# A change to a kernel

A Trainium2 kernel in raw Bass. Each change is traced through the code before it is run; then its result is given, and at the end why.

## The inputs

From the reference program:

~~~python
D_MODEL = 1024
BATCH = 1
SEQ = 256
DEPTH = 1
DEC_BATCH = 8
DEC_SEQ = 8
PAST_LEN = 1024
PAGE_SIZE = 128
HEAD_DIM = 64
N_FOX_HEADS = 8
N_MOBA_HEADS = 8
FOX_WIDTH = N_FOX_HEADS * HEAD_DIM
MOBA_WIDTH = N_MOBA_HEADS * HEAD_DIM
IN_WIDTH = 3 * FOX_WIDTH + N_FOX_HEADS + 3 * MOBA_WIDTH
FOX_QBLOCK = 128
MOBA_BLOCK = 256
MOBA_TOPK = 3
MOBA_QCHUNK = 16
T5_BUCKETS = 32
T5_MAX_DIST = 128
N_GROUPS = 4
EXPERTS_PER_GROUP = 8
N_EXPERTS = N_GROUPS * EXPERTS_PER_GROUP
TOPK_IN_GROUP = 2
D_EXPERT = D_MODEL // 4
MOE_ROW_BLOCK = 128
RMS_EPS = 1e-6
kernel_name = 'hymba_fox_moba_hmoe_decode_step'
~~~

The reference program's inputs, by name, type and shape:

~~~text
x_prompt: float32 [1, 256, 1024]
x_sample: float32 [8, 8, 1024]
cache_fox_k: float32 [1, 80, 128, 8, 64]
cache_fox_v: float32 [1, 80, 128, 8, 64]
cache_fox_logf: float32 [1, 80, 128, 8]
cache_moba_k: float32 [1, 80, 128, 8, 64]
cache_moba_v: float32 [1, 80, 128, 8, 64]
page_table: int32 [8, 8]
c_prompt: float32 [1, 1024]
c_sample: float32 [8, 1024]
w_ada: float32 [1, 1024, 6144]
b_ada: float32 [1, 6144]
g_attn: float32 [1, 1024]
w_in: float32 [1, 1024, 3080]
b_forget: float32 [1, 8]
g_out_fox: float32 [1, 512]
g_out_moba: float32 [1, 512]
t5_bias: float32 [32, 8]
w_out: float32 [1, 1024, 1024]
g_ffn: float32 [1, 1024]
w_router_group: float32 [1, 1024, 4]
b_router_group: float32 [1, 4]
w_router_expert: float32 [1, 1024, 32]
b_router_expert: float32 [1, 32]
w1: float32 [1, 32, 1024, 256]
w3: float32 [1, 32, 1024, 256]
w2: float32 [1, 32, 256, 1024]
g_final: float32 [1024]
~~~

## The kernel

This version passes the check below. Parts that the changes do not touch are left out, as marked.

~~~python
from contextlib import ExitStack
import numpy as np
import concourse.bass as bass
from concourse import mybir
F32 = mybir.dt.float32
I32 = mybir.dt.int32
U32 = mybir.dt.uint32
ALU = mybir.AluOpType
ACT = mybir.ActivationFunctionType
AX = mybir.AxisListType
P = 128
D = 1024
KC = D // P
NP = 256
NB = 8
NQ = 8
NS = NB * NQ
# ... lines 18 to 21 left out
W = H * HD
PC = W // P
# ... lines 24 to 50 left out
WROW = 384 + NQ + FWD
def make_constants():
# ... lines 53 to 58 left out
    put("ones", 1.0)
# ... lines 60 to 65 left out
    j, q = np.arange(P)[:, None], np.arange(NS)[None, :]
    put("own_mask", np.where((j // NQ == q // NQ) & (j <= q), 0.0, NEG))
    put("neg_prefix", np.where((j // NQ == q // NQ) & (j <= q), -1.0, 0.0))
# ... lines 69 to 82 left out
def make_sequence_onehot():
    seq = np.concatenate([np.zeros(NP, int), 1 + np.arange(NS) // NQ])
    return (np.arange(NSEQ)[:, None] == seq[None, :]).astype(np.float32)
def trunk_kernel(nc, ins, outs):
# ... lines 87 to 92 left out
    scr_f = nc.dram_tensor("scr_f", (H, NP), F32).ap()
    scr_w = nc.dram_tensor("scr_w", (H, P, WROW), F32).ap()
    scr_y = nc.dram_tensor("scr_y", ((NE + MAXOV) * BLK, D), F32).ap()
    with ExitStack() as ctx:
# ... lines 97 to 115 left out
        oT = hT
        cst = sb("cst", [P, NCONST])
        def const(name, rows=P):
            a, b = CONST[name]
            return cst[0:rows, a:b] if a < NCONST else early[0:rows, a - NCONST:b - NCONST]
        ident, ones = const("ident"), const("ones")
# ... lines 122 to 143 left out
        o_nat = region(512, P)
        k_out = region(10240, 6 * W).rearrange("p (g t n) -> p g t n", g=2, t=3)
        fox_tab = region(10240, H * NP).rearrange("p (h t) -> p h t", h=H)
        pr_s = region(12288, 2 * 384).rearrange("p (a n) -> p a n", a=2)
        pr_pt = region(13056, 2 * 384).rearrange("p (a n) -> p a n", a=2)
        moba_tab = region(14336, H * NP).rearrange("p (h t) -> p h t", h=H)
        s_tile = region(14336, 512)
        p_tile = region(14912, 2 * 576).rearrange("p (a n) -> p a n", a=2)
# ... lines 152 to 180 left out
        y_b3 = [region(3072, D), region(4096, D), region(17408, D)]
        small = sb("small", [P, 640])
        c_sig = small[:, 480:480 + KC * NSEQ]
        silu_cT = small[:, 560:560 + KC * NSEQ].rearrange("p (k s) -> p k s", k=KC)
        gt_sum = small[:, 0:128]
        eq4 = small[:, 128:384]
        mx_a = region(16064, 256)
        mx_b = sb("mx_b", [P, P])
        mx_col = sb("mx_col", [64, 1])
# ... lines 190 to 198 stand in the diff
        lg = small[:, 0:108].rearrange("p (t n) -> p t n", t=3)
        rt = sb("rt", [P, 254])
        g8 = rt[:, 0:24].rearrange("p (t n) -> p t n", t=3)
        gm8 = rt[:, 24:48].rearrange("p (t n) -> p t n", t=3)
        e8 = rt[:, 48:72].rearrange("p (t n) -> p t n", t=3)
        em8 = rt[:, 72:96].rearrange("p (t n) -> p t n", t=3)
        gidf = rt[:, 96:120].rearrange("p (t n) -> p t n", t=3)
        eidf = rt[:, 120:144].rearrange("p (t n) -> p t n", t=3)
        goh = rt[:, 144:156].rearrange("p (t n) -> p t n", t=3)
# ... lines 208 to 218 left out
        sel_e = small[:, 108:204].rearrange("p (t n) -> p t n", t=3)
        A = mx_a[:, 0:192].rearrange("p (a t n) -> p a t n", a=2, t=3)
        Asum = small[:, 204:300].rearrange("p (t n) -> p t n", t=3)
        rank = small[:, 300:396].rearrange("p (t n) -> p t n", t=3)
        tmp3 = small[:, 396:492].rearrange("p (t n) -> p t n", t=3)
        place_m = small[:, 492:588].rearrange("p (t n) -> p t n", t=3)
        cnt = p_half[:, 0:32]
        start = p_half[:, 32:64]
        extra = p_half[:, 64:96]
        ovb = p_half[:, 96:128]
        base64 = p_half[:, 128:160]
        ov_off = p_half[:, 160:192]
        ones32 = p_half[:, 192:224]
# ... lines 232 to 244 left out
        ps = [ctx.enter_context(nc.psum_tensor(f"ps{i}", [P, 512], F32)) for i in range(8)]
        ring_in = [sem(f"ring_in{i}") for i in range(RS)]
        pages_v_in = [sem(f"pages_v_in{i}") for i in range(RS)]
        ring_free = [sem(f"ring_free{i}") for i in range(RS)]
        exp_in = [sem(f"exp_in{i}") for i in range(ES)]
        exp_free = [sem(f"exp_free{i}") for i in range(ES)]
        table_in, cst_in, c_in, par_in, x_in, small_in = [sem(n) for n in (
            "table_in", "cst_in", "c_in", "par_in", "x_in", "small_in")]
        y_in = [sem(f"y_in{t}") for t in range(3)]
        names = """fin_x fin_scaled v_row page_no page_in c_exp ada_half ada_mm ada_row mod_tp head_tp head_ev x_tp
            x_ev_a x_ev_v sq_done ssq_done var_done sqrt_done mod_ev h_done fg_mm fg_v fg_a proj_mm proj_a
# ... lines 256 to 263 stand in the diff
        S = {n: sem(n) for n in names}
        block = ctx.enter_context(nc.Block())
        class Unit:
            def __init__(self, c, turn=None):
                self.c, self.turn = c, turn
                self.u = c if turn is None else turn * 6 + c
                self.b = c // 2 if turn is None else turn * 3 + c // 2
                self.g = self.par = c % 2
                self.slot = c % RS
            def step(self, n):
                return Unit(self.c + n, self.turn)
            def count(self, fox, moba):
                v = (self.c // 2) * (fox + moba) + (self.c % 2) * fox
                return v if self.turn is None else self.turn * 3 * (fox + moba) + v
            def times(self, n, more=0):
                return self.u * n + more
            def in_slot(self, more):
                n = self.c // RS + more
                return n if self.turn is None else self.turn * 2 + n
        NU = 2 * NB
# ... lines 284 to 300 left out
        def key_loads(u):
            n = 16 * (WLOADS[u.slot] + PAGES * (u.c // RS + 1))
            return n if u.turn is None else u.turn * (2 * 16 * PAGES) + n
# ... lines 304 to 307 left out
        def _(sp):
# ... lines 309 to 331 left out
            def pages_of(u):
                return [sp.value_load(table[0:1, bass.ds(u.b * PAGES + a, 1)], min_val=0, max_val=n_phys - 1)
                        for a in range(PAGES)]
            def load_keys(u, first, pages):
# ... lines 336 to 338 left out
                else:
                    sp.wait_ge(S["kt_ready"], u.times(2, -4))
                for a, page in enumerate(pages):
                    sp.dma_start(kd[:, a, :], cache_k[u.g][0, bass.ds(page, 1)].rearrange("r t h d -> (r t) (h d)")
                                 ).then_inc(ring_in[u.slot], 16)
            pages = pages_of(Unit(0))
            load_keys(Unit(0), True, pages)
            load_keys(Unit(1), True, pages)
            load_keys(Unit(2), True, pages_of(Unit(2)))
            with sp.Fori(0, 2) as turn:
                pages = pages_of(Unit(2, turn))
                for j in range(0, 6, 2):
                    u = Unit(2 + j, turn)
                    load_keys(u.step(1), False, pages)
                    pages = pages_of(u.step(2))
                    load_keys(u.step(2), False, pages)
            pages = pages_of(Unit(14))
            load_keys(Unit(15), False, pages)
# ... lines 357 to 367 left out
            def expert_at(w, e, pat):
                return w[0, bass.ds(e, 1)].rearrange(pat, p=P)
# ... lines 370 to 379 left out
            with sp.If(nov > 0):
                with sp.Fori(0, nov) as i:
                    e = sp.value_load(ov_i[0:1, bass.ds(i + MAXOV, 1)], min_val=0, max_val=NE - 1)
# ... lines 383 to 387 left out
        def _(pool):
# ... lines 389 to 398 left out
            pool.indirect_dma_start(logf_pages, None, cache_fox_logf[0].rearrange("r t h -> r (t h)"),
                                    bass.IndirectOffsetOnAxis(page_no[:, 0:1], 0)).then_inc(S["logf_in"], 16)
# ... lines 401 to 418 left out
            def load_values(u):
                pool.wait_ge(ring_free[u.slot], u.in_slot(3))
                vd = slot[u.slot][:, 4096:].rearrange("p (q t n) -> p q t n", q=2, t=4)
                rows = cache_v[u.g][0].rearrange("r t h d -> (r t) (h d)")
# ... lines 423 to 435 left out
            pool.wait_ge(S["wo_done"], 1)
# ... lines 437 to 440 left out
            def block_columns(e, par, first=False):
                r = pool.value_load(start_i[0:1, bass.ds(e, 1)], min_val=0, max_val=ASSIGN)
                if not first:
                    pool.wait_ge(S["h_mm"], e - 1)
                nc.gpsimd.tensor_copy(h_cur[:, par], h_sort[:, :, bass.ds(r, BLK)]).then_inc(S["hx"], 1)
# ... lines 446 to 450 left out
            for par in range(2):
                pool.wait_ge(S[f"y_dma{par}"], 32 * NE // 2)
            nov = pool.value_load(nov_i[0:1, 0:1], min_val=0, max_val=MAXOV)
            with pool.If(nov > 0):
                with pool.Fori(0, nov) as i:
                    r = pool.value_load(ov_i[0:1, bass.ds(i, 1)], min_val=0, max_val=ASSIGN)
                    nc.gpsimd.tensor_copy(h_cur[:, 0], h_sort[:, :, bass.ds(r, BLK)]).then_inc(S["ov_hx"], 1)
                    pool.wait_ge(S["y_dma0"], i * 32 + 32 * (NE // 2 + 1))
            for t, (_, n) in enumerate(TILES):
                for a, y in enumerate((y_a[0:n, t, :], y_b3[t][0:n, :])):
                    pool.indirect_dma_start(y, None, scr_y,
                                            bass.IndirectOffsetOnAxis(posu[0:n, 3 * a + t:3 * a + t + 1], 0)
                                            ).then_inc(y_in[t], 16)
        @block.scalar
        def _(act):
            act.dma_start(x_tok[:, 0:2, :], x_prompt[0].rearrange("(t p) d -> p t d", p=P)).then_inc(x_in, 16)
            act.dma_start(x_tok[0:NS, 2, :], x_sample.rearrange("b i d -> (b i) d")).then_inc(x_in, 16)
# ... lines 468 to 472 left out
            nc.scalar.activation(c_sig, ps[4][:, 0:KC * NSEQ], ACT.Exp, scale=-1.0).then_inc(S["c_exp"], 1)
# ... lines 474 to 487 left out
            for k in range(0, KC, 2):
                act.wait_ge(S["x_tp"], k + 1)
                nc.scalar.copy(xT[:, k, :], ps[k % 4][:, 0:NT]).then_inc(S["x_ev_a"], 1)
# ... lines 491 to 495 left out
            def ada_evac(r):
                act.wait_ge(*ada_full(r))
                nc.scalar.copy(ada_row[r // 4 > 0][:, r % 2, :], ps[6 + r % 2][0:NSEQ, :]).then_inc(S["ada_row"], 1)
# ... lines 499 to 504 left out
            nc.scalar.activation(work[0:H, 16000:16000 + NT], work[0:H, 15500:15500 + NT], ACT.Exp, scale=-1.0
# ... lines 506 to 509 left out
            for r in range(0, 22, 2):
                act.wait_ge(S["proj_mm"], r + 1)
                dst, src, scale = proj_evac(r)
                nc.scalar.activation(dst, src, ACT.Copy, scale=scale).then_inc(S["proj_a"], 1)
            act.wait_ge(S["proj_a"], 11)
            act.wait_ge(S["proj_v"], 11)
            for r in range(2):
                for e in range(2):
                    src = qkT[64 * r + 32 * e:64 * r + 32 * e + 32, 0:4, NP:NT] \
                        .rearrange("p c (b i) -> p b c i", b=NB)
                    for tb in range(4):
                        last = nc.scalar.copy(q_rep[32 * tb:32 * tb + 32, 0, :, r::2, e, :], src)
            last.then_inc(S["qrep_a"], 1)
            for g, (kp, ks_, vp, vs) in enumerate(((o_fk_p, o_fk_s, o_fv_p, o_fv_s),
# ... lines 524 to 528 left out
                act.dma_start(vs[0].rearrange("b i h d -> (b i) (h d)"), v_tok[0:NS, g, 2, :]
# ... lines 530 to 534 left out
                act.dma_start(ks_[0].rearrange("b i h d -> (b i) (h d)"), k_out[0:NS, g, 2, :]
# ... lines 536 to 538 left out
            act.dma_start(o_fl_s[0].rearrange("b i h -> (b i) h"), lft[0:NS, 2, :]).then_inc(S["out_dma"], 16)
            act.wait_ge(S["f_ready"], 2)
            act.dma_start(scr_f, work[0:H, 15500:15500 + NP]).then_inc(S["f_dma"], 16)
# ... lines 542 to 550 left out
            def shifted(offset, n, width):
                return bass.AP(scr_w.tensor, offset, [[WROW - 1, n], [P * WROW, H], [1, width]])
            act.dma_start(moba_tab, shifted(P - 1, P, NP)
# ... lines 554 to 556 left out
            for t in range(4):
                act.dma_start(ft[96:128, 1, :, t, :], shifted(384 + NQ + P - 32 * t, 32, NQ)
                              ).then_inc(S["own_dma"], 16)
            for b in range(NB):
                act.dma_start(own[NQ * b:NQ * b + NQ, 1, :, NQ * b:NQ * b + NQ],
                              shifted(384 + NQ, NQ, NQ)
# ... lines 563 to 565 left out
            def prompt_turned(n):
                act.wait_ge(S["pr_tp"], n + 1)
                nc.scalar.copy(pr_pt[:, n % 2, :], ps[2 + n % 2][:, 0:384]).then_inc(S["pr_pt"], 1)
# ... lines 569 to 573 left out
                                         bias=pr_m[:, n % 3, j:j + 1], accum_out=pr_l[:, n % 3, j:j + 1]
                                         ).then_inc(S["pr_exp"], 1)
                if n >= 2:
                    prompt_turned(n - 2)
            for n in (14, 15):
                prompt_turned(n)
            def copy_scores(u):
                act.wait_ge(S["scores"], u.times(1, 1))
                nc.scalar.copy(s_nat, ps[0][:, :]).then_inc(S["s_copied"], 1)
            def unit_exp(u):
# ... lines 584 to 591 stand in the diff
            qr = q_rep.rearrange("p g b h e i -> p g b (h e) i")
            def unit_query(u):
                for tb in range(4):
                    last = nc.scalar.copy(
                        q_cur[32 * tb:32 * tb + 32, u.g, :, 8 * tb:8 * tb + 8],
                        qr[32 * tb:32 * tb + 32, u.g, bass.ds(u.b, 1), :, :].rearrange("p o c i -> p (o c) i"))
                last.then_inc(S["qcur"], 1)
            for c in range(2):
                unit_query(Unit(c))
            copy_scores(Unit(0))
            for c in range(2):
                copy_scores(Unit(c + 1))
                unit_query(Unit(c + 2))
                unit_exp(Unit(c))
                if c:
                    copy_output(Unit(0))
            with act.Fori(0, 2) as turn:
                for j in range(6):
# ... lines 610 to 623 stand in the diff
                nc.scalar.activation(sq[:, k, :], oT[:, k, :], ACT.Square).then_inc(S["osq"], 1)
            for g in range(2):
                act.wait_ge(S["var_done"], 2 + g)
                nc.scalar.activation(mr[g], mr[g], ACT.Sqrt).then_inc(S["sqrt_done"], 1)
            for k in range(KC):
                act.wait_ge(S["wo_done"], k + 1)
                nc.scalar.activation(sq[:, k, :], xT[:, k, :], ACT.Square).then_inc(S["sq2"], 1)
            act.wait_ge(S["var_done"], 4)
            nc.scalar.activation(rstd[:], rstd[:], ACT.Sqrt).then_inc(S["sqrt_done"], 1)
            act.dma_start(seq_oh, seq_onehot).then_inc(S["seq_in"], 16)
            for k in range(KC):
                act.wait_ge(S["h2_normed"], k + 1)
                a, b = [modT[:, m * KC + k, 0:1] for m in (MOD_SCALE2, MOD_SHIFT2)]
                nc.scalar.activation(hT[:, k, 0:NP], hT[:, k, 0:NP], ACT.Identity, scale=a, bias=b
                                     ).then_inc(S["h2_prompt"], 1)
            for r in range(12):
                act.wait_ge(S["htok_tp"], r + 1)
                dst, src = tok_evac(r)
                nc.scalar.copy(dst, src).then_inc(S["htok_ev"], 1)
# ... lines 643 to 647 left out
            for hf in range(2):
                nc.scalar.copy(g2_row[:, 512 * hf:512 * hf + 512], ps[6 + hf][0:NSEQ, :]).then_inc(S["g2_ev"], 1)
            def gate_rows(r):
# ... lines 651 to 653 left out
                nc.scalar.copy(g_tok[0:n, t, 512 * hf:512 * hf + 512], ps[4 + r % 2][0:n, :]).then_inc(S["gt_ev"], 1)
            for r in range(3):
                gate_rows(r)
            for k in range(KC):
                act.wait_ge(S["sort_mm"], k + 1)
                nc.scalar.copy(h_sort[:, k, 0:512], ps[2 * (k % 2)][:, 0:512])
                nc.scalar.copy(h_sort[:, k, 512:ASSIGN], ps[2 * (k % 2) + 1][:, 0:ASSIGN - 512]
# ... lines 661 to 667 left out
            def block_exp(e, par, hidden_full, done):
                act.wait_ge(hidden_full, e + 1)
                nc.scalar.activation(e_sig[:, par, :], ps[par][:, 0:P], ACT.Exp, scale=-1.0).then_inc(done, 1)
            def block_turned(e, par):
                act.wait_ge(S["hid_tp"], e + 1)
                nc.scalar.copy(hid_t[:, par, :, :], ps[6][:, 0:P].rearrange("p (f t) -> p f t", f=FC)
                               ).then_inc(S["hid_t"], 1)
            def block_y_act(par, before, k, used):
                act.wait_ge(exp_free[k], used)
                if before is not None:
                    act.wait_ge(S[f"y_dma{par}"], before * 32)
                nc.scalar.copy(y_st[0:BLK, par, :], ps[2 + par][0:BLK, :]).then_inc(S["y_ev_a"], 1)
            def store_block(e, par):
                act.wait_ge(S["y_ev_a"], e + 1)
                act.wait_ge(S["y_ev_v"], e + 1)
                for hf in range(2):
                    act.dma_start(scr_y[bass.ds(e * BLK, BLK), 512 * hf:512 * hf + 512],
                                  y_st[BLK * hf:BLK * hf + BLK, par, :]).then_inc(S[f"y_dma{par}"], 16)
# ... lines 686 to 703 left out
            with act.If(nov > 0):
                with act.Fori(0, nov) as i:
# ... lines 706 to 709 left out
                    nc.scalar.copy(y_st[0:BLK, 0, :], ps[2][0:BLK, :]).then_inc(S["y_ev_a"], 1)
                    store_block(i + NE, 0)
            def final_scale(t):
                n = TILES[t][1]
                act.wait_ge(y_in[t], 32)
                nc.scalar.activation(y_a[0:n, t, :], y_a[0:n, t, :], ACT.Copy, scale=wt[0:n, 0, t:t + 1]
                                     ).then_inc(S["fin_scaled"], 1)
            def final_root(t):
# ... lines 718 to 723 left out
                nc.scalar.activation(ss, ss, ACT.Sqrt, scale=1.0 / D, bias=eps_col[0:n, :]).then_inc(S["fin_sqrt"], 1)
# ... lines 725 to 736 left out
            act.dma_start(y_sample.rearrange("b i d -> (b i) d"), x_tok2[0:NS, 2, :]).then_inc(S["fin_out"], 16)
        @block.vector
        def _(v):
            chain = [0]
            def link(ins):
                chain[0] += 1
                ins.then_inc(S["vl"], 1)
                v.wait_ge(S["vl"], chain[0])
# ... lines 745 to 748 left out
            for a in range(4):
                rows = slice(32 * a, 32 * a + 32)
                ts(v_row[rows, :], tables[rows, :].rearrange("p (g a) -> p g a", a=4)[:, :, a], float(PAGE),
                   const("lane")[rows, :], ALU.mult, ALU.add).then_inc(S["v_row"], 1)
            v.wait_ge(S["c_exp"], 1)
            link(ts(c_sig, c_sig, 1.0, None, ALU.add))
            link(nc.vector.reciprocal(c_sig, c_sig))
# ... lines 756 to 772 left out
            def modulate_sample(x, m_scale, m_shift):
                sv = x[:, :, NP:].rearrange("p k (b i) -> p k b i", b=NB)
                a = modT[:, m_scale * KC:(m_scale + 1) * KC, :]
                s = modT[:, m_shift * KC:(m_shift + 1) * KC, :]
                link(tt(sv, sv, a[:, :, 1:].unsqueeze(3).broadcast_to([P, KC, NB, NQ]), ALU.mult))
                return tt(sv, sv, s[:, :, 1:].unsqueeze(3).broadcast_to([P, KC, NB, NQ]), ALU.add)
# ... lines 779 to 800 left out
            for k in range(KC):
                a, b = [modT[:, m * KC + k, 0:1] for m in (MOD_SCALE1, MOD_SHIFT1)]
                ts(hT[:, k, 0:NP], hT[:, k, 0:NP], a, b, ALU.mult, ALU.add).then_inc(S["h_done"], 1)
# ... lines 804 to 808 left out
            def proj_round(r):
                v.wait_ge(S["proj_mm"], r + 1)
                dst, src, scale = proj_evac(r)
                ts(dst, src, scale, None, ALU.mult).then_inc(S["proj_v"], 1)
# ... lines 813 to 818 left out
            f_cum = work[0:H, 15500:15500 + NP]
            nc.vector.tensor_tensor_scan(f_cum[:, 0:P], const("ones", H), lfT[:, 0:P], 0.0, ALU.mult, ALU.add
                                         ).then_inc(S["f_ready"], 1)
            v.wait_ge(S["f_ready"], 1)
            nc.vector.tensor_tensor_scan(f_cum[:, P:NP], const("ones", H), lfT[:, P:NP], f_cum[:, P - 1:P],
# ... lines 824 to 828 left out
            nc.vector.tensor_copy(bias_rows[:, 384 + NQ:], ps[5][0:H, REV:REV + FWD]).then_inc(S["t5_ev"], 1)
# ... lines 830 to 833 left out
            nc.vector.tensor_copy(lft[0:NS, 2, :], ps[6][0:NS, 2 * H:3 * H]).then_inc(S["lf_ev"], 1)
# ... lines 835 to 842 left out
            tv = small[:, 0:128].rearrange("p (c h) -> p c h", c=16)
# ... lines 844 to 847 left out
            link(nc.vector.memset(small[:, 128:256], 0.0))
            link(tt(tv, uv[:, :, 0, :], lv[:, :, 0, :], ALU.add))
            nc.vector.tensor_copy(small[:, 128:256].rearrange("p (b q h) -> p b q h", b=NB, q=2)[:, :, 0],
# ... lines 851 to 860 left out
            om = const("own_mask", NS).unsqueeze(1).broadcast_to([NS, H, NS])
            link(tt(own[0:NS, 0], ps[0][0:NS, 256:256 + H].unsqueeze(2).broadcast_to([NS, H, NS]), om, ALU.add))
            def own_add(g):
                for r in range(2):
                    o = own[0:NS, g, r::2, :]
                    last = tt(o, o, ps[2 * g + r][0:NS, 0:4 * NS].rearrange("p (h t) -> p h t", h=4), ALU.add)
# ... lines 867 to 873 left out
            link(tt(fox_tab0, const("causal")[:, P:].unsqueeze(1).broadcast_to([P, H, P]), fox_tab[:, :, 0:P],
                    ALU.subtract))
            link(tt(fox_tab, const("causal").unsqueeze(1).broadcast_to([P, H, NP]), fox_tab, ALU.subtract))
# ... lines 877 to 893 left out
            def prompt_norm(n):
                v.wait_ge(S["pr_exp"], 2 * n + 2)
                link(nc.vector.reciprocal(pr_l[:, n % 3, :], pr_l[:, n % 3, :]))
# ... lines 897 to 899 left out
            def prompt_out(n):
                v.wait_ge(S["pr_pv"], n + 1)
                rows = slice(64 * (n % 2), 64 * (n % 2) + 64)
                nc.vector.tensor_copy(oT[rows, n // 2, 0:NP], ps[4 + n % 2][rows, 0:NP]).then_inc(S["pr_out"], 1)
# ... lines 904 to 908 left out
                if n >= 3:
                    prompt_out(n - 3)
            LINKS = (2, 9)
            sv = s_tile.rearrange("p (q h t i) -> p q h t i", q=2, h=H, t=4)
            def transpose_keys(u, q):
                if q == 0:
                    v.wait_ge(ring_in[u.slot], key_loads(u))
                    if u.c >= 2:
                        v.wait_ge(S["scores"], u.times(1, -1))
# ... lines 918 to 924 stand in the diff
                    did[0] += 1
                    ins.then_inc(S["vlc"], 1)
                    v.wait_ge(S["vlc"], u.count(*LINKS) + did[0])
                bank = ps[1]
                v.wait_ge(S["s_turned"], u.times(1, 1))
                if u.c >= 1:
                    v.wait_ge(S["p_sub"], u.times(3))
                if moba:
                    nc.vector.tensor_reduce(gt_sum.rearrange("p (c i) -> p c i", c=16),
                                            bank[:, :].rearrange("p (c t i) -> p c i t", c=16, t=4),
                                            AX.X, ALU.add).then_inc(S["gt_ready"], 1)
                    tt(s_tile, bank[:, :], far_tab, ALU.add).then_inc(S["s_added"], 1)
                else:
                    d = suffix.rearrange("p (b c) -> p b c", b=NB)[:, bass.ds(u.b, 1), :] \
                        .rearrange("p o c -> p (o c)").unsqueeze(2).broadcast_to([P, 64, NQ])
                    tt(s_tile.rearrange("p (c i) -> p c i", c=64), bank[:, :].rearrange("p (c i) -> p c i", c=64),
                       d, ALU.add).then_inc(S["s_added"], 1)
                v.wait_ge(S["s_added"], u.times(1, 1))
                if moba:
                    v.wait_ge(S["gate_mm"], u.count(0, 1) + 1)
                    g4 = ps[2][:, 0:256].rearrange("p (n c) -> p n c", n=4)
                    e4 = eq4.rearrange("p (n c) -> p n c", n=4)
                    ulink(nc.vector.tensor_reduce(drop, ps[2][:, 0:256].rearrange("p (n c) -> p c n", n=4), AX.X,
                                                  ALU.min))
                    ulink(tt(e4, g4, drop.unsqueeze(1).broadcast_to([P, 4, 64]), ALU.is_le))
                    ulink(tt(e4, e4, const("block_no").unsqueeze(2).broadcast_to([P, 4, 64]), ALU.mult))
                    ulink(nc.vector.tensor_reduce(drop, eq4.rearrange("p (n c) -> p c n", n=4), AX.X, ALU.max))
                    ulink(tt(pen, drop.unsqueeze(1).broadcast_to([P, 2, 64]),
                             const("block_id").unsqueeze(2).broadcast_to([P, 2, 64]), ALU.is_equal))
                    left_out = pen.rearrange("p q (h i) -> p (q h) i", h=H).unsqueeze(2).broadcast_to([P, 2 * H, 4, NQ])
# ... lines 955 to 957 left out
                own_u = own[:, u.g, :, bass.ds(u.b * NQ, NQ)]
                mb = mx_b[:, 0:64].rearrange("p (h i) -> p h i", h=H)
                ulink(nc.vector.tensor_reduce(mb, s_tile.rearrange("p (q h t i) -> p h i q t", q=2, h=H, t=4),
                                              AX.XY, ALU.max))
                tt(mb, mb, own_u, ALU.max).then_inc(S["max_part"], 1)
                if later is not None:
                    transpose_keys(later, 0)
                v.wait_ge(S["max_t"], u.times(1, 1))
                ulink(nc.vector.reduce_max(mx_col[:], ps[3][0:64, 0:P], AX.X))
                assert did[0] == LINKS[u.g]
# ... lines 968 to 977 stand in the diff
                for q in range(2):
# ... lines 979 to 1000 stand in the diff
            for c in range(2):
# ... lines 1002 to 1017 stand in the diff
            group_variance(0)
            for g in range(2):
                rms[0] += 1
                v.wait_ge(S["sqrt_done"], rms[0])
                link(nc.vector.reciprocal(mr[g], mr[g]))
                if g == 0:
                    group_variance(1)
                for k in range(g * PC, (g + 1) * PC):
                    stt(oT[:, k, :], oT[:, k, :], parT[:, 64 + k:65 + k], mr[g], ALU.mult, ALU.mult
                        ).then_inc(S["on_done"], 1)
            gate = modT[:, MOD_GATE1 * KC:(MOD_GATE1 + 1) * KC, :]
            so = region(17408, NS)
            for k in range(KC):
                v.wait_ge(S["wo_mm"], k + 1)
                bank = ps[2 + k % 4]
                link(tt(so.rearrange("p (b i) -> p b i", b=NB), bank[:, NP:NT].rearrange("p (b i) -> p b i", b=NB),
                        gate[:, k, 1:].unsqueeze(2).broadcast_to([P, NB, NQ]), ALU.mult))
                link(tt(xT[:, k, NP:], xT[:, k, NP:], so, ALU.add))
                stt(xT[:, k, 0:NP], bank[:, 0:NP], gate[:, k, 0:1], xT[:, k, 0:NP], ALU.mult, ALU.add
                    ).then_inc(S["wo_done"], 1)
            v.wait_ge(S["ssq2"], 1)
            inv_rms(rstd[:], ps[0][:, 0:NT], D)
            for k in range(KC):
                tt(hT[:, k, :], xT[:, k, :], rstd[:], ALU.mult).then_inc(S["h2_normed"], 1)
            v.wait_ge(S["h2_normed"], KC)
            modulate_sample(hT, MOD_SCALE2, MOD_SHIFT2).then_inc(S["h2_normed"], 1)
            v.wait_ge(S["r_mm"], 1)
# ... lines 1045 to 1049 left out
            link(tt(lg[0:NS, 2, :], ps[1][0:NS, 72:108], brow[0:NS, :], ALU.add))
# ... lines 1051 to 1056 left out
            link(tt(goh, const("iota32")[:, 0:NG].unsqueeze(1).broadcast_to([P, 3, NG]),
# ... lines 1058 to 1062 left out
            link(nc.vector.tensor_reduce(e8, sel_e.rearrange("p t (g e) -> p t e g", g=NG), AX.X, ALU.add))
# ... lines 1064 to 1068 left out
            for a in range(2):
                link(stt(ids[:, a, :].unsqueeze(2), gidf[:, :, 0:1], float(EPG), eidf[:, :, a:a + 1],
                         ALU.mult, ALU.add))
                link(tt(A[:, a], const("iota32").unsqueeze(1).broadcast_to([P, 3, NE]),
                        ids[:, a, :].unsqueeze(2).broadcast_to([P, 3, NE]), ALU.is_equal))
            link(nc.vector.memset(A[NS:, :, 2, :], 0.0))
# ... lines 1075 to 1083 left out
            for a in range(2):
                link(tt(tmp3, A[:, a], place_m, ALU.mult))
                link(nc.vector.tensor_reduce(slots[:, a, :], tmp3, AX.X, ALU.add))
# ... lines 1087 to 1099 left out
            link(ts(base64, const("iota32"), float(BLK), None, ALU.mult))
# ... lines 1101 to 1106 left out
            for a in range(2):
                link(tt(tmp3, A[:, a], place_m, ALU.mult))
                link(nc.vector.tensor_reduce(poss[:, a, :], tmp3, AX.X, ALU.add))
            link(nc.vector.tensor_copy(posu[:].rearrange("p (a t) -> p a t", a=2), poss))
            link(nc.vector.tensor_copy(start_i[:], start[0:1, :]))
            jb = const("iota_ov", 1).unsqueeze(2).broadcast_to([1, MAXOV, NE])
# ... lines 1113 to 1115 left out
            link(tt(ov_b, ov_a, const("iota32", 1).unsqueeze(1).broadcast_to([1, MAXOV, NE]), ALU.mult))
            link(nc.vector.tensor_reduce(ov_tab[:, 1, :], ov_b, AX.X, ALU.add))
# ... lines 1118 to 1121 left out
            link(nc.vector.tensor_reduce(ov_tab[:, 0, :], ov_b, AX.X, ALU.add))
# ... lines 1123 to 1125 left out
            link(nc.vector.reduce_sum(gsum, gex, AX.X))
            link(ts(wt[:, 1, :], tex, 1.0, None, ALU.add))
            link(tt(wt[:, 1, :], wt[:, 1, :], gsum, ALU.mult))
            link(nc.vector.reciprocal(wt[:, 0, :], wt[:, 1, :]))
            link(tt(wt[:, 1, :], wt[:, 0, :], tex, ALU.mult))
            nc.vector.memset(h_sort[:, :, ASSIGN:], 0.0).then_inc(S["tabs"], 1)
            def hidden(e, par, exp_sig, hid_sig):
                v.wait_ge(exp_sig, e + 1)
                a, b, s = ps[par][:, 0:P], ps[par][:, P:2 * P], e_sig[:, par, :]
                steps = [lambda: ts(s, s, 1.0, None, ALU.add), lambda: nc.vector.reciprocal(s, s),
                         lambda: tt(s, s, a, ALU.mult), lambda: tt(hid[:, par, :], s, b, ALU.mult)]
# ... lines 1137 to 1140 left out
            def block_y(e, par, before, k, used):
                v.wait_ge(exp_free[k], used)
                if before is not None:
                    v.wait_ge(S[f"y_dma{par}"], before * 32)
                nc.vector.tensor_copy(y_st[BLK:, par, :], ps[2 + par][BLK:, :]).then_inc(S["y_ev_v"], 1)
# ... lines 1146 to 1172 left out
            def final_norm(t):
# ... lines 1174 to 1176 left out
                nc.vector.reciprocal(ss_f[0:n, t:t + 1], ss_f[0:n, t:t + 1]).then_inc(S["fin_v"], 1)
# ... lines 1178 to 1185 left out
        def _(pe):
            mm, tp = nc.tensor.matmul, nc.tensor.transpose
# ... lines 1188 to 1232 left out
            tp(ps[5][:, 0:72], par_row, const("ident", 72)[:, 0:72]).then_inc(S["head_tp"], 1)
# ... lines 1234 to 1241 left out
            mm(ps[5][0:H, 0:REV + FWD], t5[:], dist_oh, start=True, stop=True).then_inc(S["t5_mm"], 1)
            for k in range(KC):
                pe.wait_ge(S["h_done"], k + 1)
                last = mm(ps[4][0:H, 0:NT], wfg[:, k, :], hT[:, k, :], start=(k == 0), stop=(k == KC - 1))
            last.then_inc(S["fg_mm"], 1)
            for r, (transposed, item, col, d) in enumerate(PROJ):
# ... lines 1248 to 1252 left out
                for k in range(KC):
                    if transposed:
                        last = mm(ps[r % 4][:, 0:NT], wv[:, k, col:col + P], hT[:, k, :],
                                  start=(k == 0), stop=(k == KC - 1))
                    else:
                        t0, n = TILES[d[1]]
                        last = mm(ps[r % 4][0:n, :], hT[:, k, t0:t0 + n], wv[:, k, col:col + W],
# ... lines 1260 to 1264 left out
            for t, (t0, n) in enumerate(TILES):
                last = tp(ps[6][0:n, t * H:(t + 1) * H], lfT[:, t0:t0 + n], const("ident", H)[:, 0:H])
# ... lines 1267 to 1271 left out
            for r in range(6):
# ... lines 1273 to 1278 left out
                for c in range(PC):
# ... lines 1280 to 1282 left out
            mm(ps[0][0:NS, 256:256 + H], const("neg_prefix", NS), lft[0:NS, 2, :], start=True, stop=True
               ).then_inc(S["own_mm"], 1)
            for g in range(2):
                for h in range(H):
                    rows = slice(64 * (h % 2), 64 * (h % 2) + 64)
                    last = mm(ps[2 * g + h % 2][0:NS, h // 2 * NS:(h // 2 + 1) * NS],
                              qkT[rows, 8 * g + 4 + h // 2, NP:],
                              qkT[rows, 8 * g + h // 2, NP:], start=True, stop=True)
# ... lines 1291 to 1293 left out
            tsum = small[:, 0:128].rearrange("p (c h) -> p c h", c=16)
            later = small[:, 128:256].rearrange("p (c h) -> p c h", c=16)
            bank = ps[5][:, :].rearrange("p (c t h) -> p c t h", c=16, t=4)
            mm(ps[5][:, :], const("suf_lo"), logf_raw, start=True, stop=False)
            mm(ps[5][:, :], const("suf_same"), logf_tb, start=False, stop=False)
            mm(bank, const("suf_page"), tsum.unsqueeze(2).broadcast_to([P, 16, 4, H]), start=False, stop=False)
            mm(bank, ones, later.unsqueeze(2).broadcast_to([P, 16, 4, H]), start=False, stop=True
# ... lines 1301 to 1306 left out
            def head_rows(n):
                return slice(64 * (n % 2), 64 * (n % 2) + 64), 8 * (n // H) + n % H // 2
            def prompt_scores(n):
                rows, c = head_rows(n)
# ... lines 1311 to 1314 left out
                q, k = qkT[rows, c, :], qkT[rows, c + 4, :]
                mm(ps[n % 2][:, 0:P], q[:, 0:P], k[:, 0:P], start=True, stop=True)
                mm(ps[n % 2][:, P:3 * P], q[:, P:NP], k[:, 0:NP], start=True, stop=True).then_inc(S["pr_smm"], 1)
# ... lines 1318 to 1324 left out
            def prompt_pv(n):
                rows, _ = head_rows(n)
                pe.wait_ge(S["pr_pt"], n + 1)
                if n >= 2:
                    pe.wait_ge(S["pr_out"], n - 1)
# ... lines 1330 to 1333 left out
                cols = slice(n % H * HD, (n % H + 1) * HD)
                o = ps[4 + n % 2]
                mm(o[rows, 0:P], v_tok[:, n // H, 0, cols], pr_pt[:, n % 2, 0:P], start=True, stop=True)
                mm(o[rows, P:NP], v_tok[:, n // H, 0, cols], pr_pt[:, n % 2, P:NP], start=True, stop=False)
                mm(o[rows, P:NP], v_tok[:, n // H, 1, cols], pr_pt[:, n % 2, NP:3 * P], start=False, stop=True
# ... lines 1339 to 1346 left out
            def unit_scores(u, half):
                if half == 0:
                    pe.wait_ge(S["qcur"], u.times(1, 1))
                    pe.wait_ge(S["kt_ready"], u.times(2, 2))
                ktv = kt[u.par].rearrange("p q (c n) -> p q c n", c=16)
                for e in range(2):
                    for strip in range(4):
                        h = 4 * half + strip
                        o = ps[0][32 * strip:32 * strip + 32, 256 * half:256 * half + 256]
                        last = mm(o.rearrange("p (q n) -> p q n", q=2), q_cur[:, u.g, 2 * h + e, :],
# ... lines 1357 to 1359 left out
            def turn_scores(u):
                pe.wait_ge(S["s_copied"], u.times(1, 1))
                if u.c >= 1:
                    pe.wait_ge(S["s_added"], u.times(1))
# ... lines 1364 to 1366 left out
                        last = tp(ps[1][:, at:at + P], s_nat[:, (half * 2 + q) * P:(half * 2 + q + 1) * P], ident)
                last.then_inc(S["s_turned"], 1)
            def unit_gate(u):
                pe.wait_ge(S["gt_ready"], u.count(0, 1) + 1)
                mm(ps[2][:, 0:P], const("half0"), gt_sum, start=True, stop=True)
                mm(ps[2][:, P:2 * P], const("half1"), gt_sum, start=True, stop=True).then_inc(S["gate_mm"], 1)
            def unit_max(u):
                pe.wait_ge(S["max_part"], u.times(1, 1))
                tp(ps[3][:, 0:P], mx_b[:], ident).then_inc(S["max_t"], 1)
# ... lines 1376 to 1386 stand in the diff
                    pe.wait_ge(pages_v_in[u.slot], u.in_slot(1) * (16 * PAGES))
                    if u.c >= 1:
                        pe.wait_ge(S["o_copied"], u.times(1))
                vv = slot[u.slot][:, 4096:].rearrange("p (g n) -> p g n", g=8)
                for j in (2 * part, 2 * part + 1):
                    for c in range(PC):
# ... lines 1393 to 1406 stand in the diff
                    if nxt is not None:
                        unit_scores(nxt, half)
                def values(*parts):
                    if prev is not None:
                        for part in parts:
                            unit_pv(prev, part)
                turn_scores(u)
                if old is not None:
                    turn_output(old)
# ... lines 1416 to 1419 left out
                    values(0)
                    unit_max(u)
                    values(1)
                    unit_bcast(u)
                    values(2, 3)
                else:
                    scores(0)
                    unit_max(u)
                    values(0)
# ... lines 1429 to 1436 stand in the diff
                unit_scores(Unit(0), half)
            for c in range(2):
                unit_step(Unit(c), Unit(c + 1), Unit(c - 1) if c else None, None)
            with pe.Fori(0, 2) as turn:
                for j in range(6):
                    u = Unit(2 + j, turn)
                    unit_step(u, u.step(1), u.step(-1), u.step(-2))
            for c in range(14, NU):
                unit_step(Unit(c), Unit(c + 1) if c + 1 < NU else None, Unit(c - 1), Unit(c - 2))
# ... lines 1446 to 1452 stand in the diff
            pe.wait_ge(ring_in[1], 16 * (WLOADS[1] + PAGES * 5 + 1))
            wv = slot[1].rearrange("p (k e) -> p k e", k=KC)
            def project(m, g):
                for k in range(g * PC, (g + 1) * PC):
                    last = mm(ps[2 + m % 4][:, 0:NT], wv[:, k, m * P:(m + 1) * P], oT[:, k, :],
                              start=(k == 0), stop=(k == KC - 1))
                if g == 1:
                    last.then_inc(S["wo_mm"], 1)
            pe.wait_ge(S["on_done"], PC)
            for m in range(4):
                project(m, 0)
            pe.wait_ge(S["on_done"], KC)
            for m in range(4):
                project(m, 1)
            for m in range(4, KC):
                pe.wait_ge(S["wo_done"], m - 3)
                for g in range(2):
                    project(m, g)
            sum_squares(0, sq, range(KC), S["sq2"], 0, S["ssq2"], ring_free[1])
# ... lines 1472 to 1480 left out
            pe.wait_ge(S["wo_done"], KC)
            for r in range(4):
                tok_turn(r)
            pe.wait_ge(S["h2_prompt"], KC)
            pe.wait_ge(S["h2_normed"], KC + 1)
            for t, (t0, n) in enumerate(TILES):
                for k in range(KC):
                    last = mm(ps[1][0:n, 36 * t:36 * t + 36], hT[:, k, t0:t0 + n], wr[:, k, :],
                              start=(k == 0), stop=(k == KC - 1))
            last.then_inc(S["r_mm"], 1)
# ... lines 1491 to 1493 left out
            for t in range(3):
                for j in range(t):
                    mm(ps[2][:, 32 * t:32 * t + 32], ones, Asum[:, j, :], start=(j == 0), stop=False)
                mm(ps[2][:, 32 * t:32 * t + 32], const("before"), Asum[:, t, :], start=(t == 0), stop=True)
            for t in range(3):
                last = mm(ps[2][:, 96:128], ones, Asum[:, t, :], start=(t == 0), stop=(t == 2))
# ... lines 1500 to 1507 left out
            def gate_rows(r):
# ... lines 1509 to 1512 left out
                mm(ps[4 + r % 2][0:n, :], seq_oh[:, t0:t0 + n], g2_row[:, 512 * hf:512 * hf + 512],
# ... lines 1514 to 1516 left out
            for k in range(KC):
                if k >= 2:
                    pe.wait_ge(S["sorted"], k - 1)
                for lo, hi, bank in ((0, 512, 2 * (k % 2)), (512, ASSIGN, 2 * (k % 2) + 1)):
                    for t, (_, n) in enumerate(TILES):
                        if k == 0 and lo == 0:
                            pe.wait_ge(S["onehot"], 2 * t + 2)
                        last = mm(ps[bank][:, 0:hi - lo], h_tok[0:n, t, k * P:(k + 1) * P], place1[0:n, t, lo:hi],
# ... lines 1525 to 1529 left out
            def block_hidden(k, par, done):
                w = w13_of[k].rearrange("p c (a f n) -> p c f a n", a=2, f=FC)
                for c in range(KC):
                    for f in range(FC):
                        o = ps[par][BLK * f:BLK * f + BLK, 0:DE].rearrange("t (a n) -> t a n", a=2)
                        last = mm(o, h_cur[:, par, c, :], w[:, c, f], start=(c == 0), stop=(c == KC - 1))
                last.then_inc(done, 1)
            def block_turn(par):
                tp(ps[6][:, 0:P], hid[:, par, :], ident).then_inc(S["hid_tp"], 1)
            def block_out(k, par, freed):
                for f in range(FC):
                    for hf in range(2):
                        last = mm(ps[2 + par][BLK * hf:BLK * hf + BLK, :], hid_t[:, par, f, :],
                                  w2_of[k][:, f, 512 * hf:512 * hf + 512], start=(f == 0), stop=(f == FC - 1))
                last.then_inc(freed, 1)
            def step_hidden(e, k, turn):
                pe.wait_ge(exp_in[k], turn * 48 + 48)
                pe.wait_ge(S["hx"], e + 1)
# ... lines 1548 to 1594 left out
_OUTS = [(1, NP, D), (NB, NQ, D),
# ... lines 1596 to 1609 left out
~~~

## The check

Each version is built for the chip and then run in the instruction-level simulator with its race detector on. The run must end, and the outputs must be finite and agree with the reference within bounds. A version can fail by a data race, a semaphore race, a deadlock, NaN or inf, wrong values, a read of memory that it has not written, or a refusal by the build. The simulator fills memory that was never written with NaN and refuses most reads of bytes that still belong to an earlier tile.

## Change 1, to the kernel above

~~~diff
--- before.py
+++ after.py
@@ -190,9 +190,8 @@
         mx_diag = work[0:64, 14848:14912]
         drop = small[:, 384:448]
         pen = small[:, 448:576].rearrange("p (q n) -> p q n", q=2)
-        rsum = small[:, 576:640]
+        rsum = small[:, 576:577]
         p_half = sb("p_half", [P, 224])
-        l_part = p_half[:, 0:128].rearrange("p (a n) -> p a n", a=2)
         pr_m = sb("pr_m", [P, 3, 2])
         pr_l = sb("pr_l", [P, 3, 2])
         pr_p = [pr_s[:, 0], pr_s[:, 1], small[:, 256:640]]
@@ -256,8 +255,8 @@
             proj_v ktok_tp ktok_ev out_dma lf_tp lf_ev f_ready f_dma t5_mm t5_ev w_dma tab_dma own_init
             own_dma own_mm own_done logf_in logf_pre suf_mm suf_done pr_smm pr_max pr_exp pr_norm pr_tp
             pr_pt pr_pv pr_out qrep_a qrep_p qcur_init qcur scores kt_ready s_added s_copied s_turned
-            o_copied o_turned o_init gt_ready gate_mm max_part max_t diag max_bc p_sub p_exp p_add lsum pv
-            o_done vl vlc vlp hx osq ossq on_done wo_mm wo_done sq2 ssq2 h2_normed h2_prompt r_mm
+            o_copied o_turned o_init gt_ready gate_mm max_part max_t diag max_bc p_sub p_exp lsum pv
+            o_done vl vlc hx osq ossq on_done wo_mm wo_done sq2 ssq2 h2_normed h2_prompt r_mm
             lg_ready sel_rdy rank_mm tabs onehot iota_done htok_tp htok_ev g2_tp g2_ev gt_mm gt_ev sort_mm
             sorted h_mm h_exp hid hid_tp hid_t y_ev_a y_ev_v y_dma0 y_dma1 ov_in ov_hx ov_h ov_exp
             ov_hid gf_in zero_set zero_dma fin_sq fin_sqrt fin_v fin_out seq_in r_a""".split()
@@ -584,8 +583,15 @@
                 act.wait_ge(S["p_sub"], u.times(3, 3))
                 nc.scalar.activation(p_tile[:, u.par, :], p_tile[:, u.par, :], ACT.Exp).then_inc(S["p_exp"], 1)
             def copy_output(u):
-                act.wait_ge(S["pv"], u.times(1, 1))
-                nc.scalar.copy(o_nat, ps[6][:, 0:P]).then_inc(S["o_copied"], 1)
+                act.wait_ge(S["lsum"], u.times(1, 1))
+                nc.scalar.activation(o_nat, ps[6][:, 0:P], ACT.Copy, scale=rsum).then_inc(S["o_copied"], 1)
+            def unit_output(u):
+                act.wait_ge(S["o_turned"], u.times(1, 1))
+                o = ps[7][:, 0:P].rearrange("p (c r i) -> p c r i", c=4, r=4)
+                for r in range(2):
+                    rows = slice(64 * r, 64 * r + 64)
+                    nc.scalar.copy(oT[rows, 4 * u.g:4 * u.g + 4, bass.ds(u.b * NQ + NP, NQ)], o[rows, :, r, :]
+                                   ).then_inc(S["o_done"], 1)
             act.wait_ge(S["qcur_init"], 1)
             act.wait_ge(S["qrep_p"], 16)
             act.wait_ge(S["qrep_a"], 1)
@@ -610,14 +616,18 @@
                     u = Unit(2 + j, turn)
                     copy_scores(u.step(1))
                     unit_query(u.step(2))
+                    unit_output(u.step(-2))
                     unit_exp(u)
                     copy_output(u.step(-1))
             for c in range(14, NU):
                 if c + 1 < NU:
                     copy_scores(Unit(c + 1))
+                unit_output(Unit(c - 2))
                 unit_exp(Unit(c))
                 copy_output(Unit(c - 1))
+            unit_output(Unit(14))
             copy_output(Unit(NU - 1))
+            unit_output(Unit(15))
             act.wait_ge(S["o_done"], 2 * NU)
             act.wait_ge(S["pr_out"], 16)
             for k in range(KC):
@@ -918,7 +928,7 @@
                 nc.vector.transpose(kt[u.par][:, q, :].rearrange("p (c a l) -> p a c l", c=16, a=4),
                                     slot[u.slot][:, 2048 * q:2048 * q + 2048]
                                     .rearrange("p (a c l) -> p a c l", c=16, a=4)).then_inc(S["kt_ready"], 1)
-            def unit_softmax(u, later, prev, old):
+            def unit_softmax(u, later, prev):
                 moba = u.g == 1
                 did = [0]
                 def ulink(ins):
@@ -968,10 +978,6 @@
                 ts(mx_diag[:], const("ident", 64)[:, 0:64], mx_col[:, 0:1], None, ALU.mult).then_inc(S["diag"], 1)
                 if later is not None:
                     transpose_keys(later, 1)
-                if prev is not None:
-                    unit_part_sums(prev)
-                if old is not None:
-                    unit_output(old)
                 v.wait_ge(S["max_bc"], u.times(1, 1))
                 m = ps[4][:, 0:64].rearrange("p (h i) -> p h i", h=H)
                 pt = p_tile[:, u.par, :]
@@ -979,22 +985,13 @@
                     tt(pt[:, 256 * q:256 * q + 256].rearrange("p (t h i) -> p h t i", h=H, t=4), sv[:, q],
                        m.unsqueeze(2).broadcast_to([P, H, 4, NQ]), ALU.subtract).then_inc(S["p_sub"], 1)
                 tt(pt[:, 512:576].rearrange("p (h i) -> p h i", h=H), own_u, m, ALU.subtract).then_inc(S["p_sub"], 1)
-            def unit_part_sums(u):
-                v.wait_ge(S["p_exp"], u.times(1, 1))
-                nc.vector.tensor_reduce(l_part[:, u.par, :],
-                                        p_tile[:, u.par, :].rearrange("p (s n) -> p n s", s=9), AX.X, ALU.add
-                                        ).then_inc(S["p_add"], 1)
-            def unit_output(u):
-                v.wait_ge(S["lsum"], u.times(1, 1))
-                nc.vector.reciprocal(rsum, ps[5][:, 0:64]).then_inc(S["vlp"], 1)
-                v.wait_ge(S["vlp"], u.times(1, 1))
-                v.wait_ge(S["o_turned"], u.times(1, 1))
-                o = ps[7][:, 0:P].rearrange("p (c r i) -> p c r i", c=4, r=4)
-                for r in range(2):
-                    rows = slice(64 * r, 64 * r + 64)
-                    tt(oT[rows, 4 * u.g:4 * u.g + 4, bass.ds(u.b * NQ + NP, NQ)], o[rows, :, r, :],
-                       rsum[rows, :].rearrange("p (c r i) -> p c r i", c=4, r=2)[:, :, r, :], ALU.mult
-                       ).then_inc(S["o_done"], 1)
+                if prev is not None:
+                    unit_weight(prev)
+            def unit_weight(u):
+                v.wait_ge(S["pv"], u.times(1, 1))
+                nc.vector.reciprocal(rsum, ps[5][:, 0:1]).then_inc(S["lsum"], 1)
+            v.wait_ge(S["pr_out"], 16)
+            nc.vector.memset(ps[5][:, 0:1], 1.0)
             nc.vector.memset(ps[6][:, 0:P], 0.0).then_inc(S["o_init"], 1)
             v.wait_ge(S["pr_pv"], 16)
             v.wait_ge(S["qcur"], 1)
@@ -1002,16 +999,14 @@
                 for q in range(2):
                     transpose_keys(Unit(c), q)
             for c in range(2):
-                unit_softmax(Unit(c), Unit(c + 2), Unit(c - 1) if c else None, None)
+                unit_softmax(Unit(c), Unit(c + 2), Unit(c - 1) if c else None)
             with v.Fori(0, 2) as turn:
                 for j in range(6):
                     u = Unit(2 + j, turn)
-                    unit_softmax(u, u.step(2), u.step(-1), u.step(-2))
+                    unit_softmax(u, u.step(2), u.step(-1))
             for c in range(14, NU):
-                unit_softmax(Unit(c), None, Unit(c - 1), Unit(c - 2))
-            unit_part_sums(Unit(15))
-            for c in range(14, NU):
-                unit_output(Unit(c))
+                unit_softmax(Unit(c), None, Unit(c - 1))
+            unit_weight(Unit(15))
             def group_variance(g):
                 v.wait_ge(S["ossq"], g + 1)
                 ts(mr[g], ps[g][:, 0:NT], 1.0 / W, EPS, ALU.mult, ALU.add).then_inc(S["var_done"], 1)
@@ -1376,11 +1371,6 @@
             def unit_bcast(u):
                 pe.wait_ge(S["diag"], u.times(1, 1))
                 mm(ps[4][:, 0:64], const("ones", 64), mx_diag[:], start=True, stop=True).then_inc(S["max_bc"], 1)
-            def unit_sum(u):
-                pe.wait_ge(S["p_add"], u.times(1, 1))
-                if u.c >= 1:
-                    pe.wait_ge(S["o_done"], u.times(2))
-                mm(ps[5][:, 0:64], ones, l_part[:, u.par, :], start=True, stop=True).then_inc(S["lsum"], 1)
             def unit_pv(u, part):
                 if part == 0:
                     pe.wait_ge(S["p_exp"], u.times(1, 1))
@@ -1393,14 +1383,23 @@
                         last = mm(ps[6][32 * c:32 * c + 16, 0:P],
                                   p_tile[:, u.par, 64 * j + 16 * c:64 * j + 16 * c + 16],
                                   vv[:, j, c * P:(c + 1) * P], start=(j == 0), stop=False)
+                    for c in range(PC):
+                        last = mm(ps[5][32 * c:32 * c + 16, 0:1],
+                                  p_tile[:, u.par, 64 * j + 16 * c:64 * j + 16 * c + 16],
+                                  ones[:, 0:1], start=(j == 0), stop=False)
                 if part == 3:
                     last.then_inc(ring_free[u.slot], 1)
                     for c in range(PC):
                         last = mm(ps[6][32 * c:32 * c + 16, 0:P], p_tile[0:NS, u.par, 512 + 16 * c:528 + 16 * c],
                                   v_tok[0:NS, u.g, 2, c * P:(c + 1) * P], start=False, stop=True)
+                    for c in range(PC):
+                        last = mm(ps[5][32 * c:32 * c + 16, 0:1], p_tile[0:NS, u.par, 512 + 16 * c:528 + 16 * c],
+                                  const("ones", NS)[:, 0:1], start=False, stop=True)
                     last.then_inc(S["pv"], 1)
             def turn_output(u):
                 pe.wait_ge(S["o_copied"], u.times(1, 1))
+                if u.c >= 1:
+                    pe.wait_ge(S["o_done"], u.times(2))
                 tp(ps[7][:, 0:P], o_nat, ident).then_inc(S["o_turned"], 1)
             def unit_step(u, nxt, prev, old):
                 def scores(half):
@@ -1429,8 +1428,6 @@
                     scores(1)
                     unit_bcast(u)
                     values(1, 2, 3)
-                if prev is not None:
-                    unit_sum(prev)
             pe.wait_ge(S["pr_out"], 16)
             pe.wait_ge(S["o_init"], 1)
             for half in range(2):
@@ -1446,7 +1443,6 @@
             turn_output(Unit(14))
             for part in range(4):
                 unit_pv(Unit(15), part)
-            unit_sum(Unit(15))
             turn_output(Unit(15))
             for g in range(2):
                 sum_squares(g, sq, range(g * PC, (g + 1) * PC), S["osq"], 0, S["ossq"])
~~~

### Trace

1. Hunks in order.
   - `rsum` shrinks to `small[:, 576:577]`; `l_part` (in `p_half`) goes.
   - Semaphores `p_add` and `vlp` go.
   - ACT: `copy_output` waits `lsum` and scales by `rsum`; a new `unit_output` reads `ps[7]`, writes `oT`, increments `o_done`. Call sites are in the Fori and the tail.
   - DVE: `unit_part_sums` and the old `unit_output` go; `unit_weight` reads `ps[5][:, 0:1]` and increments `lsum`; a memset of `ps[5][:, 0:1]` to 1.0 is added.
   - PE: `unit_sum` goes; `unit_pv` gains N=1 matmuls into `ps[5]`; `turn_output` gains an `o_done` wait.

2. Operands of `rsum`. It is [P, 1] fp32 in SBUF, used as `scale=rsum` with `ACT.Copy`, the form that `final_scale` has with `wt[0:n, 0, t:t + 1]`. Column 576 lies beyond `pen` (448:576), `drop` and `eq4`. It overlaps `pr_p[2]` (256:640), but DVE has waited `pr_out` 16 before any unit, so the prompt's use has ended. `silu_cT` (560 on) is an early value. `place_m` (492:588) comes much later, behind `sqrt_done`. Clear.

3. New matmuls. `ps[5][32 * c:32 * c + 16, 0:1]` takes a [128, 16] stationary and the [128, 1] column `ones[:, 0:1]`; the output is fp32 and starts at 0/32/64/96, as the `ps[6]` ones do. The own part uses K=64 with `const("ones", NS)[:, 0:1]`. Are the accumulation bits safe? The Trainium skill's PSUM page says that `first_mm` clears one bank over the quadrants written. Each `c` owns one quadrant, and `ps[5]` is a different bank from `ps[6]`, so the four j=0 starts do not clear each other. Nothing else on PE writes `ps[5]` between part 0 and part 3 (scores `ps[0]`, turns `ps[1]`, gate `ps[2]`, max `ps[3]`, bcast `ps[4]`, output `ps[7]`). The groups hold.

4. Unwritten rows. The reciprocal reads all 128 partitions, while the matmuls write rows 32c..32c+15 only. The other 64 rows come from `nc.vector.memset(ps[5][:, 0:1], 1.0)`; a matmul leaves inactive rows' data alone, so 1/1 = 1 there, times `ps[6]` zeros from its own memset gives 0. No NaN reaches `o_nat`.

5. Order of that memset. It has no increment; the following `ps[6]` memset increments `o_init`, for which PE waits. DVE is strict FIFO by the TensorE page, so the second's completion covers the first. Could `v.wait_ge(S["pr_out"], 16)` block DVE on its own later work? The `prompt_out` loop precedes it, and no `prompt_out` call is printed after it; PE already demands `pr_out` 16 before the first scores, on which `unit_softmax` depends. All sixteen must therefore come earlier. `pr_out` 16 also means that `pr_pv` 16 occurred, so PE has left bank 5.

6. Values. Row 32c+8r+i of `ps[6]` is head 2c+r, query i. `ps[5]` sums the same p columns over the same eight `j` and the own tile, so the row's denominator matches. The old sum covered all 128 rows of the own tile, the new one rows 0:64, the rows the numerator uses. The row's maximum contributes exp(0)=1, so no division by zero. After the transpose, `o[rows, :, r, :]` is [64, 4, 8] and goes to `oT[rows, 4g:4g+4, NP+8b...]`, the same indexing as before.

7. Reuse of `ps[5]`, `ps[6]`, `rsum`. `unit_pv(u, 0)` waits `o_copied` ≥ u; `copy_output(u-1)` waited `lsum` ≥ u, incremented by the reciprocal that read `ps[5]`. So banks 5 and 6 are both drained. `prev` in the Fori is `u.step(-1)`, c from 1 to 6, so the `u.c >= 1` guard is always taken there. The next reciprocal writes `rsum` after `pv` ≥ u+1, itself after `o_copied` ≥ u, so the ACT read of the old `rsum` is over.

8. `p_tile` reuse, with the old `p_exp` and `lsum` waits gone from DVE. `p_sub` of unit u writes `p_tile[:, u.par]`, last read by pv of u-2. `unit_weight(u-2)` ends `unit_softmax(u-1)` with `pv` ≥ u-1. Unit 5: the wait in softmax(4) is `pv` ≥ 4, i.e. unit 3 finished. Closed, transitively for the exp as well.

9. `o_nat` reuse. `copy_output(u)` follows `unit_output(u-1)` on ACT in every trip: trip 2 has `unit_output(0)` then `copy_output(1)`; the tail has `unit_output(14)` then `copy_output(15)`. `unit_output(u-1)` waited `o_turned` ≥ u, so PE's read of the old `o_nat` is complete.

10. `ps[7]` reuse. `turn_output` gets `u.step(-2)`, so c=0 at j=0; for turn 1 this is unit 6 and the guard `if u.c >= 1` skips the `o_done` wait. Is the write of `ps[7]` for unit 6 then unordered with ACT's read for unit 5? It still waits `o_copied` ≥ 7. ACT trip 7 runs `unit_output(5)`, `unit_exp(7)`, `copy_output(6)` in that order; the queue is strict FIFO, so increment 7 of `o_copied` follows the two reads of `ps[7]`. The kernel already relies on ACT order this way in `last.then_inc(S["qcur"], 1)`. The missing wait is redundant.

11. Deadlock, middle trip u=6.
   - PE step 6: `turn_scores(6)` needs `s_copied` 7 (ACT trip 5). `turn_output(4)` needs `o_copied` 5 and `o_done` 8, both from ACT trip 5: `unit_output(3)` gives 8, then `copy_output(4)`.
   - `copy_output(4)` needs `lsum` 5, from `unit_weight(4)` at the end of softmax(5), which needs `pv` 5 from PE step 5. Softmax(5) needs `max_bc` 6, also PE step 5.
   - ACT trip 5 `unit_output(3)` needs `o_turned` 4, from PE step 5's head.
   - PE step 6 pv(5) needs `p_exp` 6 and `o_copied` 5, ACT trip 5. DVE softmax(6) needs `s_turned` 7 and the PE step 6 replies, and its final wait on `pv` 6 comes after all three `p_sub`, so it holds nothing back that step 6 needs.
   Every edge goes to an earlier trip or an earlier place in the same one.

12. First and last trips. c=0: `prev` None, no weight. c=1: `unit_weight(0)`, then `copy_output(Unit(0))`; no output is due. ACT tail c=14, 15 emits `unit_output(12)`, `(13)`, then 14 and 15, so `o_done` reaches 32 for `act.wait_ge(S["o_done"], 2 * NU)`. PE: `turn_output(14)` needs `o_copied` 15, `o_done` 28 (unit 13, in trip 15); pv(15) needs `o_copied` 15; `unit_weight(15)` needs `pv` 16; `turn_output(15)` needs `o_copied` 16, `o_done` 30. All are supplied.

13. Later users. `oT` is now written by ACT; ACT's Square waits `o_done`, and DVE's later `stt` waits `sqrt_done` from ACT. `project` writes `ps[5]` for m=3 after `on_done`, behind the last reciprocal. `ring_free` now rides on a later matmul than the one reading the slot; matmuls complete in program order. No printed line still uses `p_add`, `vlp` or `l_part`; the left-out lines cannot be checked for them.

14. Weighing. No fault is found. The riskiest access is PE's `ps[7]` write for unit 6 without the `o_done` wait; `copy_output(6)` following `unit_output(5)` on ACT, behind `pe.wait_ge(S["o_copied"], ...)`, closes it. Residual doubt is the one-column fp32 matmul and the race detector's treatment of FIFO order. A pass is the forecast.

Verdict before the run: it passes the check (chance of passing: 87 in 100).

### Result

The version passed the check. It also gave the right result on a Trainium2 chip.

## Why change 1 passed

A near version failed with a data race:

~~~text
RaceCondition: Single-core race (core 0)
WRITE(ps5) without proper synchronization with prior op READ(ps5) which is DVE instruction #231, but this WRITE is only synchronized with DVE instructions through #229.
Prior Instruction I-3324 : DVE TensorCopy wait:S[pr_pv]>=16 out=[dt.float32@xh_set+332480:[[5120, 64], [1, 256]]] in=[dt.float32@ps5_set+32768:[[512, 64], [1, 256]]]  update:S[pr_out]++1
Current Instruction I-3325 : DVE Memset out=[dt.float32@ps5_set:[[512, 128], [1, 1]]] mode=Const constant=1065353216 
~~~

From that version to this one:

~~~diff
--- before.py
+++ after.py
@@ -991,4 +991,5 @@
                 v.wait_ge(S["pv"], u.times(1, 1))
                 nc.vector.reciprocal(rsum, ps[5][:, 0:1]).then_inc(S["lsum"], 1)
+            v.wait_ge(S["pr_out"], 16)
             nc.vector.memset(ps[5][:, 0:1], 1.0)
             nc.vector.memset(ps[6][:, 0:P], 0.0).then_inc(S["o_init"], 1)
~~~

The easiest place to break was the new `nc.vector.memset(ps[5][:, 0:1], 1.0)`. Bank 5 is one of the two banks that `prompt_out` empties through `ps[4 + n % 2]`, and that read is a Vector `tensor_copy` on the same engine. The line that keeps the memset right is `v.wait_ge(S["pr_out"], 16)`: all sixteen copies have completed before the bank is overwritten.

The near version differs only by lacking that line. Its message names the pair: the DVE TensorCopy reading `ps5`, which updates `pr_out`, and the DVE Memset of `ps5`, synchronized with DVE instructions only through #229 while the read is #231. So the rule that decides comes from the message: the checker does not take program order on the Vector queue as ordering a write after an earlier read. PE's own `pe.wait_ge(S["pr_out"], 16)` gave DVE nothing.

The memset gives the reciprocal a known value in the rows that the new matmuls leave alone: they write rows `32 * c:32 * c + 16`, and the reciprocal reads all 128. Later reuse of bank 5 is closed by the chain `pv`, `lsum`, `o_copied`, the last awaited in `unit_pv` part 0.

The trace in hindsight. The forecast was right. Step 5 met the deciding line but tested only whether it blocks DVE; it named PE leaving bank 5, not the DVE copy out of bank 5 that the wait orders.

Step 10 holds: in the Fori `old` is `u.step(-2)`, with c from 0 to 5, and its number is `turn * 6 + c`, so c=0 is unit 0 in turn 0 and unit 6 in turn 1. Unit 0 has no earlier output to wait for, and unit 6 is covered by the ACT order that the step names.

Steps 5, 9 and 10 lean on queue order within one engine; the pass settles the doubt over one-column matmuls, here on the chip too. Step 13 left unseen lines open.

To carry over. When a Vector instruction newly overwrites what an earlier Vector instruction read in a PSUM bank, look for a wait that covers that read (here on its own semaphore, `pr_out`) or an explicit drain before the write; position later in the same queue did not satisfy the race detector here.
